# A change to a kernel

A Trainium2 kernel in raw Bass. Each change is traced through the code before it is run; then its result is given, and at the end why.

## The inputs

From the reference program:

~~~python
D_MODEL = 1024
BATCH = 1
SEQ = 512
DEPTH = 2
DEC_BATCH = 8
DEC_SEQ = 4
PAST_LEN = 2048
PAGE_SIZE = 128
MIX_WIDTH = D_MODEL
HEAD_DIM = 64
GLA_HEADS = 4
GLA_DV = (MIX_WIDTH // 2) // GLA_HEADS
GLA_DK = GLA_DV // 2
GLA_QK_W = GLA_HEADS * GLA_DK
GLA_V_W = GLA_HEADS * GLA_DV
GATE_RANK = 16
GATE_NORM = 16.0
GLA_CHUNK = 64
SWA_HEADS = (MIX_WIDTH - GLA_V_W) // HEAD_DIM
SWA_KV_HEADS = 2
SWA_GROUP = SWA_HEADS // SWA_KV_HEADS
SWA_Q_W = SWA_HEADS * HEAD_DIM
SWA_KV_W = SWA_KV_HEADS * HEAD_DIM
WINDOW = 128
ROT_DIM = HEAD_DIM // 4
ROPE_THETA = 500000.0
D_FF = 2816
EPS = 1e-6
IN_SPLITS = (GLA_QK_W, GLA_QK_W, GLA_V_W, GLA_V_W, GATE_RANK, SWA_Q_W, SWA_KV_W, SWA_KV_W)
IN_WIDTH = 2 * GLA_QK_W + 2 * GLA_V_W + GATE_RANK + SWA_Q_W + 2 * SWA_KV_W
kernel_name = 'hymba_gla_swa_macaron_step'
_drawn_inputs = setup_inputs
def setup_inputs(seed: int = 0) -> dict:
    key = jax.random.key(seed)
    ks = jax.random.split(key, 24)
    f32 = jnp.float32
    win_buf = min(WINDOW, PAST_LEN)
    def nrm(k, shape, scale):
        return jax.random.normal(k, shape, f32) * scale
    def gain(k, shape):
        return 1.0 + 0.02 * jax.random.normal(k, shape, f32)
    return {
        'x_prompt': nrm(ks[0], (BATCH, SEQ, D_MODEL), 1.0),
        'x_sample': nrm(ks[1], (DEC_BATCH, DEC_SEQ, D_MODEL), 1.0),
        'state_gla': nrm(ks[2], (DEPTH, DEC_BATCH, GLA_HEADS, GLA_DK, GLA_DV), 0.5),
        'cache_swa_k': nrm(ks[3], (DEPTH, DEC_BATCH, win_buf, SWA_KV_HEADS, HEAD_DIM), 1.0),
        'cache_swa_v': nrm(ks[4], (DEPTH, DEC_BATCH, win_buf, SWA_KV_HEADS, HEAD_DIM), 1.0),
        'norm_ffn1': gain(ks[5], (DEPTH, D_MODEL)),
        'w_ffn1_gu': nrm(ks[6], (DEPTH, D_MODEL, 2 * D_FF), D_MODEL ** -0.5),
        'w_ffn1_down': nrm(ks[7], (DEPTH, D_FF, D_MODEL), D_FF ** -0.5),
        'norm_mix': gain(ks[8], (DEPTH, D_MODEL)),
        'w_in': nrm(ks[9], (DEPTH, D_MODEL, IN_WIDTH), D_MODEL ** -0.5),
        'w_gate_up': nrm(ks[10], (DEPTH, GATE_RANK, GLA_QK_W), GATE_RANK ** -0.5),
        'b_gate': nrm(ks[11], (DEPTH, GLA_QK_W), 0.1),
        'gla_norm': gain(ks[12], (DEPTH, GLA_V_W)),
        'attn_sinks': nrm(ks[13], (DEPTH, SWA_HEADS), 0.5),
        'swa_norm': gain(ks[14], (DEPTH, SWA_Q_W)),
        'w_out': nrm(ks[15], (DEPTH, MIX_WIDTH, D_MODEL), MIX_WIDTH ** -0.5),
        'norm_ffn2': gain(ks[16], (DEPTH, D_MODEL)),
        'w_ffn2_gu': nrm(ks[17], (DEPTH, D_MODEL, 2 * D_FF), D_MODEL ** -0.5),
        'w_ffn2_down': nrm(ks[18], (DEPTH, D_FF, D_MODEL), D_FF ** -0.5),
        'norm_final': gain(ks[19], (D_MODEL,)),
    }
def setup_inputs(seed=0):
    import zlib
    import numpy as np
    out = dict(_drawn_inputs(seed))
    spreads = {}
    factors = {'norm_ffn1': 3.562,
     'gla_norm': 20.95,
     'attn_sinks': 4.601,
     'swa_norm': 12.931,
     'norm_ffn2': 6.334,
     'norm_final': 7.98}
    for name, (base, spread) in spreads.items():
        noise = np.random.default_rng([zlib.crc32(name.encode()), seed]).standard_normal(out[name].shape)
        drawn = base * np.exp(spread * noise) if base else spread * noise
        out[name] = __import__('jax').numpy.asarray(drawn.astype(out[name].dtype))
    for name, factor in factors.items():
        out[name] = (out[name] * factor).astype(out[name].dtype)
    return out
~~~

## The kernel

This version passes the check below. Parts that the changes do not touch are left out, as marked.

~~~python
from contextlib import ExitStack
import numpy as np
import concourse.bass as bass
from concourse import mybir
F32 = mybir.dt.float32
F32R = mybir.dt.float32r
I32 = mybir.dt.int32
ALU = mybir.AluOpType
ACT = mybir.ActivationFunctionType
AX_X = mybir.AxisListType.X
P = 128
D = 1024
DEPTH = 2
SEQ = 512
NB = 8
NT = 4
SAMP = NB * NT
T = SEQ + SAMP
TH = T // 2
KT = D // P
D_FF = 2816
FT = D_FF // P
# ... lines 23 to 32 left out
CH_FFN = CH_GU + KT * DN_CH
# ... lines 34 to 38 left out
CH_MIX = CH_IN + KT
CH_LAYER = 2 * CH_FFN + CH_MIX
CH_ALL = DEPTH * CH_LAYER
PLAIN = 4
NST = FT - PLAIN
KH = KT // 2
WB = KH * P
# ... lines 46 to 51 left out
SUMS = ["S1", "S3", "S2", "S4"]
# ... lines 53 to 56 left out
GU_PAIR = [0, 2, 1, 0, 2, 1, 0, 2]
# ... lines 58 to 118 left out
def trunk(nc, xT, x_park, stream, gains, lparams, wa2, cos_t, sin_t, swa_mask, samp_mask, gla_mask,
# ... lines 120 to 130 left out
    with ctx:
# ... lines 132 to 150 left out
        rs = sb("rs", [P, T])
        g_buf = sb("g_buf", [P, 2, T])
        a_buf = sb("a_buf", [P, 2, T])
        ssum = sb("ssum", [P, T])
# ... lines 155 to 217 left out
        ps = ctx.enter_context(nc.psum_tensor("ps", [P, 8, 512], F32))
        def pair(i):
            return ps[:, 2 * i:2 * i + 2, 0:TH]
        def halves(ap):
            return ap.rearrange("p (h n) -> p h n", h=2)
        def act_of(half, f):
            t = acts[half][:, f if half == 0 else FT - 1 - f, :, :]
            return t[:, 0, :], t[:, 1, :]
        def act_at(half, i, per, f0):
            t = acts[half][:, i * per + f0 if half == 0 else i * -per + (FT - 1 - f0), :, :]
            return t[:, 0, :], t[:, 1, :]
        def operand(ring, j):
            return ring[:, j // 2, j % 2 * WB:(j % 2 + 1) * WB]
        def source(op, v, half):
            if op in ("A11", "A12"):
# ... lines 233 to 239 stand in the diff
            i = 0 if op == "S3" else 1
# ... lines 241 to 246 stand in the diff
        def s_tile(u):
            return (g_buf, sq_buf)[u % 2][:, :, :].rearrange("p a n -> p (a n)")[:, 0:1024]
        def unit_rows(u):
            if u == len(UNITS):
                return [(g, slice(g * 512, g * 512 + WIN + SAMP)) for g in range(2)]
            return [(a, slice(a * 256 + (0 if UNITS[u][0] else WIN), (a + 1) * 256)) for a in range(4)]
        p_t = a_buf[:, :, :].rearrange("p a n -> p (a n)")
        def sq_tile(j):
            return (g_buf, sq_buf)[j // 2][:, j % 2, :]
# ... lines 256 to 260 left out
        def sem(name):
            return ctx.enter_context(nc.semaphore(name))
        raw_loaded = [sem(f"raw_loaded{i}") for i in range(RAW)]
        hi_ready = sem("hi_ready")
        lo_ready = sem("lo_ready")
        chunk_done = sem("chunk_done")
        gate_scaled = sem("gate_scaled")
# ... lines 268 to 273 stand in the diff
        op_high = sem("op_high")
        pool_low = sem("pool_low")
# ... lines 276 to 281 stand in the diff
        u3_made = sem("u3_made")
        right_made = sem("right_made")
        unit_out = sem("unit_out")
        b_step = sem("b_step")
        b_made = sem("b_made")
        b_high = sem("b_high")
        b_ready = sem("b_ready")
# ... lines 289 to 296 left out
        norm_root = sem("norm_root")
        rs_ready = sem("rs_ready")
# ... lines 299 to 317 left out
        first, last = m[m_names[0]].num, m[m_names[-1]].num
# ... lines 319 to 325 left out
        U3_LEAD = 1
        def x_count(l, p, n):
            return l * (3 * KT) + (p * KT + n + 1 + KT)
        def pair_loads(l, half, v, i=None):
            n = l * (NST * 16) + (half * NST // 2 + v // 2 + 1) * 16
            return n if i is None else n + i * 16
        block = ctx.enter_context(nc.Block())
        @block.sync
        def _(sp):
            def whole(l, p, c):
                n = l * PL_LAYER + p
                if n >= RAW:
                    sp.wait_ge(lo_ready, n + 1 - RAW)
                sp.dma_start(w_raw[:, p % RAW, :], stream[l * CH_LAYER + c]).then_inc(raw_loaded[p % RAW], 16)
            def block(l, half, v, name):
                part = 0 if name in ("A11", "A21") else WB
                src = l * CH_LAYER + half * (CH_FFN + CH_MIX) + 2 * (PLAIN + v) + (name[1] == "2")
                done = blk_loaded[name + "ab"[v % 2] if name == "A22" else name]
                sp.dma_start(source(name, v, half), stream[src, :, part:part + WB]).then_inc(done, 16)
            def after_sum(n, name):
                sp.wait_ge(sum_made, n * 4 + SUMS.index(name) + 1)
            def after_low(n, name):
                sp.wait_ge(pool_low, n * 5 + POOL_LOW.index(name) + 1)
            def unit_blocks(l, half, v):
# ... lines 350 to 358 stand in the diff
                    after_sum(n - 1, "S3")
                block(l, half, v, "A21")
                if v:
                    after_sum(n - 1, "S2")
                    after_low(n - 1, "A11")
                block(l, half, v, "A11")
                if v:
                    after_sum(n - 1, "S4")
                    after_low(n - 1, "A12")
                block(l, half, v, "A12")
            def ffn_half(l, half):
# ... lines 370 to 373 left out
                sp.wait_ge(h_ready, l * (3 * KT) + (half * 2 + 1) * KT)
                for n in range(KT):
                    sp.dma_start(x_park[:, n, :], xs[half][:, n, :]).then_inc(x_parked, 16)
                for v in range(1, NST):
# ... lines 378 to 381 left out
                for q in range(2):
                    sp.dma_start(w_raw[:, q, :], stream[l * CH_LAYER + c + q]).then_inc(raw_loaded[q], 16)
                whole(l, p + 2, c + 2)
                whole(l, p + 3, c + 3)
                sp.wait_ge(prod_done, unit(l, half, NST) * 7)
                sp.wait_ge(x_parked, (2 * l + half + 1) * KT * 16)
                for k in range(KT):
                    sp.dma_start(xs[1 - half][:, k, :], x_park[:, k, :]).then_inc(x_back, 16)
# ... lines 390 to 396 left out
            for n in range(KT):
                sp.wait_ge(y_ready, n + 1)
                sp.dma_start(y_d[:, n, :], x_end[:, n, :]).then_inc(y_stored, 16)
            sp.wait_ge(y_stored, KT * 16)
            sp.wait_ge(caches_moved, DEPTH * 32)
        @block.gpsimd
        def _(pool):
            pool.memset(ones[:, :], 1.0).then_inc(ones_set, 1)
            def low(l, p, i=None, per=0):
                n = l * PL_LAYER + (p + 1)
                pool.wait_ge(hi_ready, n if i is None else n + i * per)
                pool.tensor_tensor(w_lo[:, p % RING, :], w_raw[:, p % RAW, :], w_hi[:, p % RING, :].bitcast(F32),
                                   ALU.subtract).then_inc(lo_ready, 1)
            def unit_low(l, half, v, i=None):
                n = unit(l, half, v, i)
                for op in POOL_LOW:
                    j = OPS.index(op)
                    pool.wait_ge(op_high, n * 7 + (j + 1))
                    pool.tensor_tensor(operand(w_lo, j), source(op, v, half), operand(w_hi, j).bitcast(F32),
                                       ALU.subtract).then_inc(pool_low, 1)
# ... lines 417 to 434 left out
        def _(pe):
# ... lines 436 to 443 left out
            def model_tile(dst, chunk, slot, h, hb=None):
                pe.wait_ge(lo_ready, chunk + 1)
                for k in range(KT):
                    if hb is not None and k >= 5:
                        pe.wait_ge(h_ready, hb + (k + 1))
                    ins = product(dst, slot, k * P, h[:, 0, k, :], h[:, 1, k, :], k == 0, k == KT - 1)
                return ins
            def norm_sum(phase):
                pe.wait_ge(ssum_ready, phase + 1)
                square_sum(pair(3), ssum).then_inc(norm_summed, 1)
            def unit_product(half, v, op):
                right, at, fresh = PRODUCTS[op]
                j, r = OPS.index(op), RHS.index(right)
                hi, lo = operand(w_hi, j), operand(w_lo, j)
                for k in range(KH):
                    for w, x in ((hi, 0), (lo, 0), (hi, 1)):
                        ins = pe.matmul(bank(v, at), w[:, k * P:(k + 1) * P], rhs[half][:, k, x, r, :],
                                        start=fresh and k == 0 and w is hi and x == 0,
                                        stop=k == KH - 1 and x == 1, skip_group_check=not fresh)
                ins.then_inc(prod_done, 1)
            def window(l, half, v, i=None):
                n = unit(l, half, v, i)
                for op in OPS:
                    if op in POOL_LOW:
                        pe.wait_ge(pool_low, n * 5 + (POOL_LOW.index(op) + 1))
# ... lines 469 to 483 stand in the diff
                        pe.wait_ge(top_silu, n + 1)
                    unit_product(half, v, op)
            def ffn_half(l, half):
                ch = l * PL_LAYER + half * (PL_FFN + CH_MIX)
                fb = l * (2 * FT) + half * FT
                gb = l * (2 * PLAIN) + half * PLAIN
                hb = l * (3 * KT) + half * 2 * KT
                pe.wait_ge(h_ready, hb + 5)
# ... lines 492 to 498 stand in the diff
                        norm_sum(l * 3 + half * 2)
                pe.wait_ge(b_ready, l * (2 * KH) + (half + 1) * KH)
                window(l, half, 0)
                window(l, half, 1)
# ... lines 503 to 513 stand in the diff
                        at = t * DN_CH + c
                        pe.wait_ge(lo_ready, ch + (PL_GU + at + 1))
                        for k in range(c * KT, min(FT, (c + 1) * KT)):
                            if t == 0:
                                pe.wait_ge(act_ready, fb + (k + 1))
                            ins = product(pair(DOWN_PAIR[q]), at % RING, (k - c * KT) * P, *act_of(half, k),
                                          k == 0, k == FT - 1)
                        ins.then_inc(chunk_done, 1)
            def output_half(ch, half, n, dst):
                c = CH_IN + half * 4 + n // 2
                pe.wait_ge(lo_ready, ch + (c + 1))
                for k in range(4):
                    if n == 0:
                        pe.wait_ge(m["mix_ready"], half * 4 + k + 1)
                    ins = product(dst, c % RING, (n % 2 * 4 + k) * P, *mixed(half * 4 + k),
                                  k == 0, k == 3)
                ins.then_inc(chunk_done if n % 2 else m["in_done"], 1)
            def square_sum(dst, squares):
                for hf in range(2):
                    ins = pe.matmul(dst[:, hf, :], ones[:, :], squares[:, hf * TH:(hf + 1) * TH],
                                    start=True, stop=True)
                return ins
            def mixer(l):
                ch = l * PL_LAYER + PL_MIX
                hb = l * (3 * KT) + KT
                for pos, (step, i) in enumerate(STEPS):
                    if step == "in":
# ... lines 541 to 545 left out
                        dst = pair(job_pair(i))
# ... lines 547 to 554 left out
                        if name[0] == "z":
                            pr = int(name[1])
                            pe.wait_ge(m["loaded"], 16 * N_LOADS)
                            pe.wait_ge(m["in_used"], JOBS.index("a") + 1)
# ... lines 559 to 577 left out
                    elif step == "vstr":
                        pe.wait_ge(m["in_used"], 2)
                        pe.wait_ge(norm_root, l * 3 + 2)
                        for tb in range(5):
                            w = P if tb < 4 else SAMP
                            dst = ps[0:w, 6, tb * P:(tb + 1) * P] if tb < 4 else ps[0:w, 7, 0:P]
# ... lines 584 to 638 left out
                    elif step == "samp_t":
                        pe.wait_ge(m["normed"], len(UNITS) + 1)
                        pe.wait_ge(m["attn_out"], len(UNITS))
                        src = s_tile(0)
# ... lines 643 to 672 left out
                    elif step == "vtr":
# ... lines 674 to 681 left out
                        if i < 4:
                            pe.wait_ge(m["in_used"], JOBS.index(f"vG{i}") + 1)
# ... lines 684 to 711 left out
                    elif step == "o":
# ... lines 713 to 720 left out
                        for h in range(GH):
                            pr, hh = divmod(h, 2)
                            at, bank = pr * P, 6 + hh
# ... lines 724 to 807 left out
        def _(act):
            def high_part(l, p, freed=None):
# ... lines 810 to 812 left out
                else:
                    act.wait_ge(prod_done, freed)
                act.activation(w_hi[:, p % RING, :], w_raw[:, p % RAW, :], ACT.Copy).then_inc(hi_ready, 1)
            def square(l, p, n):
                act.wait_ge(x_ready, x_count(l, p, n))
                x, sq = (x_end if p == 2 else x_mid), (sq_buf if p == 1 else a_buf)
                dst = ssum[:, :] if n == 0 else sq[:, n % 2, :]
                act.activation(dst, x[:, n, :], ACT.Square).then_inc(sq_ready, 1)
            def root(phase):
                act.wait_ge(norm_summed, phase + 1)
                act.activation(halves(rs[:, :]), pair(3), ACT.Sqrt, bias=eps[:, :],
                               scale=1.0 / D).then_inc(norm_root, 1)
            def unit_high(l, half, v, op, i=None):
                n = unit(l, half, v, i)
                j = OPS.index(op)
                if v:
                    act.wait_ge(prod_done, n * 7 + (j + 1 - 7))
                else:
                    act.wait_ge(chunk_done, l * PL_LAYER + (half * (PL_FFN + CH_MIX) + PL_GU - RING + j // 2 + 1))
                if op[0] == "S":
                    done = {"S1": "S2", "S2": "S4"}.get(op, op)
                    act.wait_ge(sum_made, n * 4 + (SUMS.index(done) + 1))
                elif op == "A22":
                    act.wait_ge(blk_loaded["A22" + "ab"[v % 2]], pair_loads(l, half, v, i))
# ... lines 837 to 842 stand in the diff
            def rhs_high(l, half, j):
                act.wait_ge(b_made, l * (2 * KH) + (half * KH + j + 1))
                act.activation(rhs[half][:, j, 0, :, :], b_tmp[half][:, j % 2, 0:7, :], ACT.Copy).then_inc(b_high, 1)
            def window(l, half, v, last=False, i=None):
                n = unit(l, half, v, i)
                f = PLAIN + v
                pb = half * (PL_FFN + CH_MIX) + PL_GU
                def coming(op):
                    if not last:
                        unit_high(l, half, v + 1, op, i)
                def down_chunk(c, freed):
                    if last:
# ... lines 855 to 867 stand in the diff
                act.wait_ge(prod_done, n * 7 + 4)
                nf = l * (2 * FT) + (half * FT + f)
                act.wait_ge(a_made, nf if i is None else nf + i * 2)
                act.activation(g_buf[:, 0, 0:TH], bank(v, 0), ACT.Silu).then_inc(top_silu, 1)
                coming("A12")
                down_chunk(1, 4)
                coming("S4")
                act.wait_ge(t_made, n + 1)
                act.activation(g_buf[:, 0, TH:T], g_buf[:, 0, TH:T], ACT.Silu).then_inc(silu_done, 1)
                coming("S3")
                down_chunk(2, 6)
                coming("A22")
                down_chunk(3, 7)
            def ffn_half(l, half):
# ... lines 882 to 902 stand in the diff
                act.wait_ge(x_parked, l * (2 * KT * 16) + (half + 1) * (KT * 16))
                with act.Fori(0, (NST - 2) // 2) as i:
# ... lines 905 to 910 stand in the diff
                            high_part(l, pb + PL_GU + n * DN_CH + c + RING)
                    square(l, half * 2, n)
            def mixer(l):
                c0 = PL_MIX
                steps = [0]
                def link(ins):
# ... lines 917 to 919 left out
                for pos, (step, i) in enumerate(STEPS):
# ... lines 921 to 943 left out
                    elif step == "vstr":
                        act.wait_ge(m["vst_done"], 1)
                        act.activation(vs_tok[:, 0:4, :], ps[:, 6, :].rearrange("p (b n) -> p b n", b=4),
                                       ACT.Copy).then_inc(m["vst_out"], 1)
                        act.activation(vs_tok[0:SAMP, 4, :], ps[0:SAMP, 7, 0:P],
                                       ACT.Copy).then_inc(m["vst_out"], 1)
# ... lines 950 to 959 left out
                    elif step == "ptr":
# ... lines 961 to 964 left out
                        act.activation(p_t[:, 0:1024].rearrange("p (a n) -> p a n", a=4)[:, :, o:256],
                                       ps[:, 6:8, :].rearrange("p b n -> p (b n)")
                                       .rearrange("p (a n) -> p a n", a=4)[:, :, o:256],
                                       ACT.Copy).then_inc(m["pt_out"], 1)
                    elif step == "samp_t":
                        act.wait_ge(m["st_done"], 1)
                        act.wait_ge(m["pv_done"], len(UNITS))
                        act.activation(p_t[:, 0:256], ps[:, 6, 0:256], ACT.Copy).then_inc(m["st_out"], 1)
                        act.activation(p_t[0:SAMP, 256:512], ps[0:SAMP, 6, 256:512],
                                       ACT.Copy).then_inc(m["st_out"], 1)
                    elif step == "gatef":
                        z = (t1, shuf)[i]
                        act.wait_ge(m["in_used"], JOBS.index(f"z{i}") + 1)
# ... lines 978 to 989 left out
                    elif step == "vtr":
                        act.wait_ge(m["vtr_done"], i + 1)
                        if i < 4:
                            act.activation(v_tok[:, 0:4, i * P:(i + 1) * P],
                                           ps[:, 6 if i == 3 else 7, :].rearrange("p (b n) -> p b n", b=4),
                                           ACT.Copy).then_inc(m["v_out"], 1)
                        else:
                            act.activation(v_tok[0:SAMP, 4, :], ps[0:SAMP, 7, :],
                                           ACT.Copy).then_inc(m["v_out"], 1)
                    elif step == "kltr":
                        act.wait_ge(m["kltr_done"], i + 1)
                        if i < 2:
                            act.activation(klT[:, 0:4, i * P:(i + 1) * P],
                                           ps[:, 4 + i, :].rearrange("p (b n) -> p b n", b=4),
                                           ACT.Copy).then_inc(m["kl_out"], 1)
                        else:
                            act.activation(klT[0:SAMP, 4, :], ps[0:SAMP, 4, 0:2 * P],
                                           ACT.Copy).then_inc(m["kl_out"], 1)
# ... lines 1008 to 1014 left out
                    elif step == "silu":
                        act.wait_ge(m["in_used"], JOBS.index(f"rG{i}") + 1)
# ... lines 1017 to 1030 left out
                    elif step in ("smix", "gmix"):
                        k = i + (4 if step == "gmix" else 0)
                        act.wait_ge(m["mix_made"], k + 1)
                        src = qS[:, i, :] if step == "smix" else a_buf[:, i % 2, :]
                        act.activation(mixed(k)[0], src, ACT.Copy).then_inc(m["mix_high"], 1)
# ... lines 1036 to 1075 left out
            for n in range(KT):
                if n % 2 == 0:
                    q = n // 2
                    act.wait_ge(raw_loaded[q % RAW], (q // RAW + 1) * 16)
                    act.activation(w_hi[:, q, :], w_raw[:, q % RAW, :], ACT.Copy).then_inc(hi_ready, 1)
                dst = ssum[:, :] if n == 0 else a_buf[:, n % 2, :]
# ... lines 1082 to 1084 left out
                act.activation(dst, x_end[:, n, :], ACT.Square).then_inc(sq_ready, 1)
# ... lines 1086 to 1094 left out
        def _(dve):
            def rope_swap():
                return [8 + i if i < 8 else i - 8 if i < 16 else i for i in range(32)]
            def new_h(n, gain, step, squares, x, h, sq):
                dve.tensor_scalar(h[:, 0, n, :], x[:, n, :], gain, None, ALU.mult).then_inc(h_step, 1)
                k = n + max(n - 2, 0) + 1
                dve.wait_ge(h_step, step + k)
                dve.scalar_tensor_tensor(out=h[:, 1, n, :], in0=x[:, n, :], scalar=gain,
                                         in1=h[:, 0, n, :].bitcast(F32), op0=ALU.mult,
                                         op1=ALU.subtract).then_inc(h_ready, 1)
# ... lines 1105 to 1109 left out
            def add_square(n, squares, out_sem, sq):
                dve.wait_ge(sq_ready, squares)
                dve.tensor_tensor(ssum[:, :], ssum[:, :], sq[:, n % 2, :], ALU.add).then_inc(out_sem, 1)
            def scale_ready(phase):
                dve.wait_ge(norm_root, phase + 1)
                dve.reciprocal(rs[:, :], rs[:, :]).then_inc(rs_ready, 1)
            def boundary(l, p, evacuate):
                x, h, sq = ((x_mid, h_mid, a_buf), (x_mid, h_mid, sq_buf), (x_end, h_end, a_buf))[p]
                for n in range(KT):
                    evacuate(n)
                    dve.wait_ge(x_ready, x_count(l, p, n))
                    if n == 0:
                        dve.wait_ge(lp_loaded, l * 16 + 32)
                    new_h(n, lp[:, LG + p * KT + n:LG + p * KT + n + 1], l * (3 * B_STEPS) + (p + 1) * B_STEPS,
# ... lines 1124 to 1153 stand in the diff
                dve.wait_ge(op_high, n * 7 + (j + 1))
                dve.tensor_tensor(operand(w_lo, j), source(op, v, half), operand(w_hi, j).bitcast(F32),
                                  ALU.subtract).then_inc(dve_low, 1)
            def plain_gate(l, half, f):
                dve.wait_ge(chunk_done, l * PL_LAYER + (half * (PL_FFN + CH_MIX) + 2 * f + 1))
                if f:
                    dve.wait_ge(a_made, l * (2 * FT) + (half * FT + f))
                dve.tensor_tensor(halves(g_buf[:, 0, :]), pair(GU_PAIR[2 * f]), halves(rs[:, :]),
# ... lines 1162 to 1190 stand in the diff
                dve.wait_ge(b_step, n + 4)
                dve.tensor_tensor(b[:, 4, :], b[:, 2, :], b[:, 3, :], ALU.add).then_inc(b_step, 1)
                dve.wait_ge(b_step, n + 5)
                dve.tensor_tensor(b[:, 6, :], b[:, 1, :], b[:, 4, :], ALU.subtract).then_inc(b_made, 1)
            def rhs_low(l, half, j):
                dve.wait_ge(b_high, l * (2 * KH) + (half * KH + j + 1))
                dve.tensor_tensor(rhs[half][:, j, 1, :, :], b_tmp[half][:, j % 2, 0:7, :],
                                  rhs[half][:, j, 0, :, :].bitcast(F32), ALU.subtract).then_inc(b_ready, 1)
# ... lines 1199 to 1205 stand in the diff
                n = unit(l, half, v, i)
                f = PLAIN + v
                na = l * (2 * FT) + (half * FT + f)
                if i is not None:
# ... lines 1210 to 1228 stand in the diff
                if not last:
                    unit_low(l, half, v + 1, "S1", i)
                    unit_low(l, half, v + 1, "S2", i)
                dve.wait_ge(prod_done, n * 7 + 5)
                dve.wait_ge(v_made, n + 1)
                dve.wait_ge(a_made, na)
                dve.tensor_tensor(g_buf[:, 0, TH:T], bank(v, 2), ssum[:, 0:TH], ALU.subtract).then_inc(t_made, 1)
                dve.wait_ge(prod_done, n * 7 + 6)
                if v:
# ... lines 1238 to 1246 stand in the diff
                dve.wait_ge(rs_ready, l * 3 + (half * 2 + 1))
                if half == 0:
                    dve.wait_ge(lp_loaded, l * 16 + 32)
# ... lines 1250 to 1279 stand in the diff
                    for v in (1, 2):
# ... lines 1281 to 1288 stand in the diff
                    x = xs[1 - half]
                    dve.scalar_tensor_tensor(out=halves(x[:, n, :]), in0=pair(DOWN_PAIR[n % 4]), scalar=0.5,
                                             in1=halves(x[:, n, :]), op0=ALU.mult,
                                             op1=ALU.add).then_inc(x_ready, 1)
                boundary(l, half * 2, evacuate)
            def mixer(l):
                cb = l * PL_LAYER + PL_MIX
# ... lines 1296 to 1300 left out
                def stats(u, src, mask, n, w, o, sink):
                    s = s_tile(u).rearrange("p (a n) -> p a n", a=n)[:, :, o:o + w]
                    dve.scalar_tensor_tensor(out=s, in0=src, scalar=HD ** -0.5,
                                             in1=mask.unsqueeze(1).to_broadcast([P, n, w]),
                                             op0=ALU.mult, op1=ALU.add).then_inc(m["masked"], 1)
# ... lines 1306 to 1309 left out
                    dve.tensor_tensor(q[:, 8:8 + n], q[:, 4:4 + n], lp[:, SK + sink:SK + sink + n],
                                      ALU.add).then_inc(m["statted"], 1)
# ... lines 1312 to 1316 left out
                def low_part(k, full):
# ... lines 1318 to 1321 left out
                    dve.tensor_tensor(lo, full, hi.bitcast(F32),
                                      ALU.subtract).then_inc(m["mix_ready"], 1)
                def klm_mask(b):
                    if b >= 2:
                        dve.wait_ge(m["gkv_done"], b - 1)
                    dve.tensor_scalar(klm[0:SAMP, b % 2, :], klT[0:SAMP, 4, :], bm[0:SAMP, b:b + 1], None,
                                      ALU.mult).then_inc(m["klm_made"], 1)
                for pos, (step, i) in enumerate(STEPS):
# ... lines 1330 to 1333 left out
                    elif step == "norm":
                        scale_ready(l * 3 + 1)
                        dve.wait_ge(rs_ready, l * 3 + 2)
# ... lines 1337 to 1340 left out
                    elif step == "evac":
                        name = JOBS[i]
                        src = pair(job_pair(i))
                        if name[:3] == "out":
                            n = int(name[3])
                            out_done(0, n)
                            dve.tensor_tensor(halves(x_mid[:, n, :]), src, halves(x_mid[:, n, :]),
                                              ALU.add).then_inc(m["in_used"], 1)
                            continue
                        if name[0] == "z":
                            pr = int(name[1])
                            dve.wait_ge(m["in_done"], pr + 1)
                            dve.tensor_scalar(halves((t1, shuf)[pr][:, :]), src, lp[:, BG + pr:BG + pr + 1],
                                              None, ALU.add).then_inc(m["in_used"], 1)
                            continue
                        c = in_chunk(name) + (1 if name == "a" else 0)
                        dst = {"kS": kS, "vS": vS, "a": aT}.get(name)
                        if dst is None:
                            t = {"kG": kG, "qG": qG, "vG": vG, "rG": rG, "qS": qS}[name[:2]]
                            dst = t[:, int(name[2]), :]
                        else:
                            dst = dst[:, :]
# ... lines 1363 to 1365 left out
                    elif step == "rope":
# ... lines 1367 to 1372 left out
                        dve.tensor_tensor(t, t, shuf[:, :], ALU.add).then_inc(m["roped"], 1)
                        dve.wait_ge(m["roped"], i + 1)
                    elif step == "samp_q":
                        src = qS[:, :, SEQ:T].rearrange("p j (b t) -> p j b t", t=NT)
# ... lines 1377 to 1380 left out
                    elif step == "score":
# ... lines 1382 to 1388 left out
                        src = ps[:, 4:6, :].rearrange("p b n -> p (b n)").rearrange("p (a n) -> p a n", a=4)
# ... lines 1390 to 1567 left out
    half = HD // 8
# ... lines 1569 to 1599 left out
        for half, n in enumerate(("1", "2")):
# ... lines 1601 to 1675 left out
~~~

## The check

Each version is built for the chip and then run in the instruction-level simulator with its race detector on. The run must end, and the outputs must be finite and agree with the reference within bounds. A version can fail by a data race, a semaphore race, a deadlock, NaN or inf, wrong values, a read of memory that it has not written, or a refusal by the build. The simulator fills memory that was never written with NaN and refuses most reads of bytes that still belong to an earlier tile.

## Change 1, to the kernel above

~~~diff
--- before.py
+++ after.py
@@ -233,7 +233,7 @@
                 return w_raw[:, 0, 0:WB] if op == "A11" else w_raw[:, 0, WB:2 * WB]
             if op in ("A21", "A22"):
                 if op == "A22" and v % 2:
-                    return rs[:, 0:WB]
+                    return g_buf[:, 1, 0:WB]
                 return w_raw[:, 1, 0:WB] if op == "A21" else w_raw[:, 1, WB:2 * WB]
             if op in ("S1", "S2"):
                 return ps[:, 6 if op == "S1" else 7, 0:WB]
@@ -241,6 +241,8 @@
             return s_tmp0[half][:, i, 0:WB] if v == 0 else s_tmp[i][:, :]
         def bank(v, i):
             return ps[:, v % 2 * 3 + i, 0:TH]
+        def both(v):
+            return ps[:, v % 2 * 3:v % 2 * 3 + 2, 0:TH]
         def unit(l, half, v, i=None):
             n = l * (2 * NST) + (half * NST + v)
             return n if i is None else n + i * 2
@@ -268,6 +270,7 @@
         silu_done = sem("silu_done")
         up_used = sem("up_used")
         a_made = sem("a_made")
+        act_high = sem("act_high")
         act_ready = sem("act_ready")
         blk_loaded = {b: sem("loaded_" + b) for b in ("A11", "A12", "A21", "A22a", "A22b")}
         sum_made = sem("sum_made")
@@ -276,6 +279,9 @@
         dve_low = sem("dve_low")
         prod_done = sem("prod_done")
         copied = sem("copied")
+        staged = sem("staged")
+        rs_spread = sem("rs_spread")
+        w_made = sem("w_made")
         v_made = sem("v_made")
         top_silu = sem("top_silu")
         t_made = sem("t_made")
@@ -350,9 +356,7 @@
                 n = unit(l, half, v)
                 if v == 0:
                     sp.wait_ge(lo_ready, l * PL_LAYER + half * (PL_FFN + CH_MIX) + PL_GU)
-                elif v == 1:
-                    sp.wait_ge(up_used, (2 * l + half + 1) * PLAIN)
-                else:
+                elif v >= 2:
                     after_low(n - 2, "A22")
                 block(l, half, v, "A22")
                 if v:
@@ -469,15 +473,14 @@
                     else:
                         pe.wait_ge(dve_low, n * 2 + (1 if op == "S1" else 2))
                     if op == "A11":
-                        if v < 2:
+                        if v == 0:
                             pe.wait_ge(gate_scaled, l * (2 * PLAIN) + (half + 1) * PLAIN)
-                            pe.wait_ge(up_used, l * (2 * PLAIN) + ((half + 1) * PLAIN - 1 + v))
-                        else:
-                            pe.wait_ge(unit_out, n - 1)
+                        na = l * (2 * FT) + (half * FT + PLAIN + v - 1)
+                        pe.wait_ge(act_ready, na if i is None else na + i * 2)
                     elif op == "A12":
-                        pe.wait_ge(copied, n * 2 + 1)
+                        pe.wait_ge(copied, n + 1)
                     elif op == "S4":
-                        pe.wait_ge(copied, n * 2 + 2)
+                        pe.wait_ge(w_made, n + 1)
                     elif op == "S3":
                         pe.wait_ge(v_made, n + 1)
                     elif op == "A22":
@@ -492,7 +495,7 @@
                 for q in range(PL_GU):
                     if q >= 3:
                         f, up = divmod(q - 3, 2)
-                        pe.wait_ge(up_used if up else gate_scaled, gb + (f + 1))
+                        pe.wait_ge(act_ready if up else gate_scaled, (fb if up else gb) + (f + 1))
                     model_tile(pair(GU_PAIR[q]), ch + q, q % RING, hs[half],
                                hb if q == 0 else None).then_inc(chunk_done, 1)
                     if q == 0:
@@ -503,11 +506,10 @@
                 with pe.Fori(0, (NST - 2) // 2) as i:
                     for v in (2, 3):
                         window(l, half, v, i)
-                n = unit(l, half, NST)
                 for t in range(KT):
                     q = t % 4
                     if t < 4:
-                        pe.wait_ge(unit_out, n - 1 if t < 2 else n)
+                        pe.wait_ge(act_ready, fb + (FT - 1 if t < 2 else FT))
                     else:
                         pe.wait_ge(x_ready, x_count(l, half * 2, t - 4))
                     for c in range(DN_CH):
@@ -837,6 +839,27 @@
                 else:
                     act.wait_ge(blk_loaded[op], n * 16 + 16)
                 act.activation(operand(w_hi, j), source(op, v, half), ACT.Copy).then_inc(op_high, 1)
+            def act_part(l, half, f, src, dst, i=None):
+                n = l * (2 * FT) + (half * FT + f + 1)
+                act.wait_ge(a_made, n if i is None else n + i * 2)
+                act.activation(halves(dst[0]), src, ACT.Copy).then_inc(act_high, 1)
+            def plain_part(l, half, f):
+                act_part(l, half, f, pair(GU_PAIR[2 * f + 1]), act_of(half, f))
+            def stage(l, half, v, i=None):
+                n = unit(l, half, v, i)
+                act.wait_ge(blk_loaded["A22" + "ab"[v % 2]], pair_loads(l, half, v, i))
+                if v == 0:
+                    act.wait_ge(b_made, l * (2 * KH) + (half + 1) * KH)
+                else:
+                    act.wait_ge(dve_low, n * 2 - 1)
+                act.activation(ps[:, 6, 0:WB], source("A22", v, half), ACT.Copy).then_inc(staged, 1)
+                act.wait_ge(blk_loaded["A11"], n * 16 + 16)
+                if v:
+                    act.wait_ge(dve_low, n * 2)
+                act.activation(ps[:, 7, 0:WB], source("A11", v, half), ACT.Copy).then_inc(staged, 1)
+            def spread(phase):
+                act.wait_ge(rs_ready, phase + 1)
+                act.activation(pair(3), halves(rs[:, :]), ACT.Copy).then_inc(rs_spread, 1)
             def plain_silu(l, half, f):
                 act.wait_ge(gate_scaled, l * (2 * PLAIN) + (half * PLAIN + f + 1))
                 act.activation(g_buf[:, 0, :], g_buf[:, 0, :], ACT.Silu).then_inc(silu_done, 1)
@@ -855,13 +878,17 @@
                         high_part(l, pb + c, n * 7 + freed)
                 if v == 0:
                     unit_high(l, half, 0, "A22")
+                if not last:
+                    stage(l, half, v + 1, i)
+                if v == 0:
+                    plain_part(l, half, PLAIN - 1)
+                else:
+                    act_part(l, half, f - 1, both(v - 1),
+                             act_at(half, i, 2, f - 1) if i is not None else act_of(half, f - 1), i)
                 act.wait_ge(prod_done, n * 7 + 1)
                 act.wait_ge(u3_made, n + U3_LEAD)
                 act.activation(a_buf[:, 1, 0:TH], bank(v, 0), ACT.Copy).then_inc(copied, 1)
                 coming("A11")
-                act.wait_ge(prod_done, n * 7 + 2)
-                act.wait_ge(right_made, n + U3_LEAD)
-                act.activation(a_buf[:, 1, TH:T], bank(v, 2), ACT.Copy).then_inc(copied, 1)
                 coming("S1")
                 down_chunk(0, 2)
                 coming("S2")
@@ -882,21 +909,26 @@
                 pb = half * (PL_FFN + CH_MIX)
                 high_part(l, pb + 4)
                 root(l * 3 + half * 2)
+                spread(l * 3 + half * 2)
                 plain_silu(l, half, 0)
                 rhs_high(l, half, 0)
+                plain_part(l, half, 0)
                 high_part(l, pb + 5)
                 rhs_high(l, half, 1)
+                plain_silu(l, half, 1)
                 high_part(l, pb + 6)
-                plain_silu(l, half, 1)
+                plain_part(l, half, 1)
                 rhs_high(l, half, 2)
-                rhs_high(l, half, 3)
                 high_part(l, pb + 7)
                 unit_high(l, half, 0, "A11")
                 plain_silu(l, half, 2)
+                rhs_high(l, half, 3)
+                plain_part(l, half, 2)
+                stage(l, half, 0)
+                unit_high(l, half, 0, "A12")
                 unit_high(l, half, 0, "S1")
+                plain_silu(l, half, 3)
                 unit_high(l, half, 0, "S2")
-                unit_high(l, half, 0, "A12")
-                plain_silu(l, half, 3)
                 unit_high(l, half, 0, "S4")
                 unit_high(l, half, 0, "S3")
                 window(l, half, 0)
@@ -905,6 +937,7 @@
                     for v in (1, 2):
                         window(l, half, v, i=i)
                 window(l, half, NST - 1, last=True)
+                act_part(l, half, FT - 1, both(NST - 1), act_of(half, FT - 1))
                 for n in range(KT):
                     for c in range(DN_CH):
                         if l * PL_LAYER + pb + PL_GU + n * DN_CH + c + RING < DEPTH * PL_LAYER:
@@ -1124,30 +1157,25 @@
                           l * (3 * KT) + (p + 1) * KT, x, h, sq)
             def unit_sum(l, half, v, name, i=None):
                 n = unit(l, half, v, i)
-                ops = {"S1": ("A21", "A22"), "S3": ("A21", "A11"), "S2": ("S1", "A11"), "S4": ("S2", "A12")}[name]
                 if name == "S1":
                     dve.wait_ge(blk_loaded["A21"], n * 16 + 16)
-                    dve.wait_ge(blk_loaded["A22" + "ab"[v % 2]], pair_loads(l, half, v, i))
-                    if v == 0:
-                        dve.wait_ge(norm_root, l * 3 + (half * 2 + 1))
-                    else:
-                        dve.wait_ge(sum_made, n * 4)
-                        dve.wait_ge(dve_low, n * 2)
+                    dve.wait_ge(staged, n * 2 + 1)
+                    first, second = ps[:, 6, 0:WB], source("A21", v, half)
                 elif name == "S3":
-                    dve.wait_ge(blk_loaded["A11"], n * 16 + 16)
+                    dve.wait_ge(staged, n * 2 + 2)
                     if v == 1:
                         dve.wait_ge(chunk_done, l * PL_LAYER + (half * (PL_FFN + CH_MIX) + PL_GU))
                     if v >= 2:
                         dve.wait_ge(pool_low, n * 5 + (POOL_LOW.index("S3") + 1 - 5))
+                    first, second = ps[:, 7, 0:WB], source("A21", v, half)
                 elif name == "S2":
-                    if v:
-                        dve.wait_ge(dve_low, n * 2)
-                    dve.wait_ge(sum_made, n * 4 + (SUMS.index("S1") + 1))
+                    dve.wait_ge(sum_made, n * 4 + (SUMS.index("S3") + 1))
+                    first, second = ps[:, 6, 0:WB], source("A11", v, half)
                 else:
                     dve.wait_ge(blk_loaded["A12"], n * 16 + 16)
                     dve.wait_ge(sum_made, n * 4 + (SUMS.index("S2") + 1))
-                dve.tensor_tensor(source(name, v, half), source(ops[0], v, half), source(ops[1], v, half),
-                                  ALU.add).then_inc(sum_made, 1)
+                    first, second = ps[:, 7, 0:WB], source("A12", v, half)
+                dve.tensor_tensor(source(name, v, half), first, second, ALU.add).then_inc(sum_made, 1)
             def unit_low(l, half, v, op, i=None):
                 n = unit(l, half, v, i)
                 j = OPS.index(op)
@@ -1162,29 +1190,32 @@
                                   ALU.mult).then_inc(gate_scaled, 1)
             def plain_up(l, half, f):
                 dve.wait_ge(chunk_done, l * PL_LAYER + (half * (PL_FFN + CH_MIX) + 2 * f + 2))
-                dve.tensor_tensor(halves(g_buf[:, 1, :]), pair(GU_PAIR[2 * f + 1]), halves(rs[:, :]),
-                                  ALU.mult).then_inc(up_used, 1)
+                up = pair(GU_PAIR[2 * f + 1])
+                dve.tensor_tensor(up, up, halves(rs[:, :]), ALU.mult).then_inc(up_used, 1)
                 dve.wait_ge(up_used, l * (2 * PLAIN) + (half * PLAIN + f + 1))
-            def act_full(l, half, f, dst, i=None):
+                act_full(l, half, f, up)
+            def plain_low(l, half, f):
+                act_low(l, half, f, pair(GU_PAIR[2 * f + 1]), act_of(half, f))
+            def act_full(l, half, f, up, i=None):
                 n = l * (2 * FT) + (half * FT + f + 1)
                 dve.wait_ge(silu_done, n if i is None else n + i * 2)
-                if f:
-                    dve.wait_ge(act_ready, n - 1 if i is None else n - 1 + i * 2)
-                dve.tensor_tensor(dst[0], g_buf[:, 0, :], g_buf[:, 1, :], ALU.mult)
-                dve.tensor_tensor(a_buf[:, 0, :], g_buf[:, 0, :], g_buf[:, 1, :], ALU.mult).then_inc(a_made, 1)
-            def act_low(l, half, f, dst, i=None):
+                dve.tensor_tensor(up, up, halves(g_buf[:, 0, :]), ALU.mult).then_inc(a_made, 1)
+            def act_low(l, half, f, src, dst, i=None):
                 n = l * (2 * FT) + (half * FT + f + 1)
-                dve.wait_ge(a_made, n if i is None else n + i * 2)
-                dve.tensor_tensor(dst[1], a_buf[:, 0, :], dst[0].bitcast(F32), ALU.subtract).then_inc(act_ready, 1)
+                dve.wait_ge(act_high, n if i is None else n + i * 2)
+                dve.tensor_tensor(halves(dst[1]), src, halves(dst[0].bitcast(F32)),
+                                  ALU.subtract).then_inc(act_ready, 1)
             def rhs_full(l, half, j):
                 b = b_tmp[half][:, j % 2, :, :]
                 n = l * (KH * 5 * 2) + (half * KH + j) * 5
-                if j >= 2:
+                if j == 0:
+                    dve.wait_ge(rs_spread, l * 2 + half + 1)
+                elif j >= 2:
                     dve.wait_ge(b_ready, l * (2 * KH) + (half * KH + j - 1))
                 gain = lp[:, LG1:LG1 + KT] if half == 0 else lp[:, LG + KT:LG + 2 * KT]
                 for k, dst in ((j, b[:, 0:8:7, :]), (j + KH, b[:, 1:3, :])):
                     dve.scalar_tensor_tensor(out=dst, in0=halves(xs[half][:, k, :]), scalar=gain[:, k:k + 1],
-                                             in1=halves(rs[:, :]), op0=ALU.mult, op1=ALU.mult).then_inc(b_step, 1)
+                                             in1=pair(3), op0=ALU.mult, op1=ALU.mult).then_inc(b_step, 1)
                 dve.wait_ge(b_step, n + 2)
                 dve.tensor_tensor(b[:, 3, :], b[:, 0, :], b[:, 7, :], ALU.subtract).then_inc(b_step, 1)
                 dve.tensor_tensor(b[:, 5, :], b[:, 7, :], b[:, 2, :], ALU.subtract).then_inc(b_step, 1)
@@ -1199,7 +1230,7 @@
             def left_up(l, half, v, i=None):
                 n = unit(l, half, v, i)
                 dve.wait_ge(prod_done, n * 7 + 7)
-                dve.tensor_tensor(g_buf[:, 1, 0:TH], bank(v, 0), ssum[:, TH:T], ALU.add).then_inc(unit_out, 1)
+                dve.tensor_tensor(bank(v, 0), bank(v, 0), ssum[:, TH:T], ALU.add).then_inc(unit_out, 1)
                 dve.wait_ge(unit_out, n + 1)
                 dve.wait_ge(right_made, n + 1 + U3_LEAD)
             def window(l, half, v, last=False, i=None):
@@ -1210,19 +1241,23 @@
                     na = na + i * 2
                 if v == 0:
                     plain_up(l, half, PLAIN - 1)
+                    src, dst = pair(GU_PAIR[2 * PLAIN - 1]), act_of(half, f - 1)
                 else:
                     left_up(l, half, v - 1, i)
-                dst = act_at(half, i, 2, f - 1) if i is not None else act_of(half, f - 1)
-                act_full(l, half, f - 1, dst, i)
+                    src, dst = both(v - 1), act_at(half, i, 2, f - 1) if i is not None else act_of(half, f - 1)
+                    act_full(l, half, f - 1, src, i)
                 if not last:
                     unit_sum(l, half, v + 1, "S1", i)
                     unit_sum(l, half, v + 1, "S3", i)
-                act_low(l, half, f - 1, dst, i)
+                act_low(l, half, f - 1, src, dst, i)
                 if not last:
                     unit_sum(l, half, v + 1, "S2", i)
                     unit_sum(l, half, v + 1, "S4", i)
+                dve.wait_ge(prod_done, n * 7 + 2)
+                dve.wait_ge(copied, n + 1)
+                dve.wait_ge(right_made, n + U3_LEAD)
+                dve.tensor_tensor(a_buf[:, 1, TH:T], bank(v, 2), a_buf[:, 1, 0:TH], ALU.add).then_inc(w_made, 1)
                 dve.wait_ge(prod_done, n * 7 + 3)
-                dve.wait_ge(copied, n * 2 + 1)
                 if v:
                     dve.wait_ge(t_made, n)
                 dve.tensor_tensor(ssum[:, 0:TH], bank(v, 1), a_buf[:, 1, 0:TH], ALU.subtract).then_inc(v_made, 1)
@@ -1238,9 +1273,8 @@
                     dve.wait_ge(unit_out, n)
                 dve.tensor_tensor(ssum[:, TH:T], bank(v, 1), a_buf[:, 1, 0:TH], ALU.subtract).then_inc(u3_made, 1)
                 dve.wait_ge(u3_made, n + 1 + U3_LEAD)
-                dve.wait_ge(copied, n * 2 + 2)
-                dve.tensor_tensor(g_buf[:, 1, TH:T], ssum[:, TH:T], a_buf[:, 1, TH:T],
-                                  ALU.subtract).then_inc(right_made, 1)
+                dve.wait_ge(w_made, n + 1)
+                dve.tensor_tensor(bank(v, 1), bank(v, 1), a_buf[:, 1, TH:T], ALU.subtract).then_inc(right_made, 1)
             def ffn_half(l, half):
                 cb = l * PL_LAYER + half * (PL_FFN + CH_MIX)
                 scale_ready(l * 3 + half * 2)
@@ -1250,30 +1284,25 @@
                 plain_gate(l, half, 0)
                 rhs_full(l, half, 0)
                 plain_up(l, half, 0)
-                act_full(l, half, 0, act_of(half, 0))
                 rhs_full(l, half, 1)
+                plain_gate(l, half, 1)
                 rhs_low(l, half, 0)
-                act_low(l, half, 0, act_of(half, 0))
-                plain_gate(l, half, 1)
+                plain_low(l, half, 0)
+                rhs_low(l, half, 1)
+                plain_up(l, half, 1)
                 rhs_full(l, half, 2)
-                rhs_low(l, half, 1)
+                plain_low(l, half, 1)
+                plain_gate(l, half, 2)
+                rhs_low(l, half, 2)
                 rhs_full(l, half, 3)
-                rhs_low(l, half, 2)
-                plain_up(l, half, 1)
-                act_full(l, half, 1, act_of(half, 1))
+                plain_up(l, half, 2)
+                plain_low(l, half, 2)
                 rhs_low(l, half, 3)
-                act_low(l, half, 1, act_of(half, 1))
-                plain_gate(l, half, 2)
-                unit_sum(l, half, 0, "S1")
-                unit_sum(l, half, 0, "S3")
-                unit_sum(l, half, 0, "S2")
-                unit_sum(l, half, 0, "S4")
+                for name in SUMS:
+                    unit_sum(l, half, 0, name)
+                plain_gate(l, half, 3)
                 unit_low(l, half, 0, "S1")
-                plain_up(l, half, 2)
-                act_full(l, half, 2, act_of(half, 2))
                 unit_low(l, half, 0, "S2")
-                act_low(l, half, 2, act_of(half, 2))
-                plain_gate(l, half, 3)
                 window(l, half, 0)
                 dve.wait_ge(x_parked, l * (2 * KT * 16) + (half + 1) * (KT * 16))
                 with dve.Fori(0, (NST - 2) // 2) as i:
@@ -1281,8 +1310,8 @@
                         window(l, half, v, i=i)
                 window(l, half, NST - 1, last=True)
                 left_up(l, half, NST - 1)
-                act_full(l, half, FT - 1, act_of(half, FT - 1))
-                act_low(l, half, FT - 1, act_of(half, FT - 1))
+                act_full(l, half, FT - 1, both(NST - 1))
+                act_low(l, half, FT - 1, both(NST - 1), act_of(half, FT - 1))
                 dve.wait_ge(x_back, l * (2 * KT * 16) + (half + 1) * (KT * 16))
                 def evacuate(n):
                     dve.wait_ge(chunk_done, cb + (PL_GU + DN_CH * (n + 1)))
~~~

### Trace

**Step 1, the diff in order.**
- `source`: odd A22 moves from `rs` to `g_buf[:, 1, 0:WB]`. `both(v)` names banks 0-1 or 3-4.
- New semaphores: `act_high`, `staged`, `rs_spread`, `w_made`.
- SP: the v == 1 wait on `up_used` goes.
- PE window: A11 waits on `act_ready`, A12 on `copied` n+1, S4 on `w_made`. Gate/up tiles and down tiles wait on `act_ready`.
- ACT: adds `act_part`, `plain_part`, `stage` (writes banks 6, 7) and `spread` (writes `pair(3)`). The window loses its second copy. The prologue is reordered, and `unit_high` A12 now stands before S1.
- DVE: sums read PSUM staging, up products stay in PSUM, the W sum is added, `right_made` writes `bank(v, 1)`, and the prologue is reordered.

**Step 2, sizes and operands.** WB = 4*128 = 512, and `g_buf[:, 1, :]` has 544 columns, so it fits. Each bank holds 512 fp32, so `ps[:, 6, 0:WB]` is a full bank. S1 takes ps6 and A21, S3 takes ps7 and A21, S2 takes ps6 and A11, S4 takes ps7 and A12: one PSUM input each. The PSUM page says a second one reads as zeros on VectorE. `act_full` has PSUM in0 and SBUF in1. `right_made` reads bank 1 and `a_buf`. All are legal.

**Step 3, does the algebra survive?** Old right half: (bank1 - copy0) - bank2. New: W = bank2 + copy0, then bank1 - W. Same value. Old gate*up with up = raw*rs; new `up` is scaled in place and then multiplied by the gate. Same value. S1 lands in ps6, S3 reads ps7 before S2 overwrites it (`sum_made` S3 is awaited), and S4 reads ps7 = S2. Nothing is lost.

**Step 4, banks 6 and 7.** `spread` waits `rs_ready` phase+1 and writes `pair(3)`. `rhs_full(0)` waits `rs_spread` l*2+half+1. `stage(0)` waits `b_made` for all KH = 4, so every reader of `pair(3)` has finished. For a later unit n, ps6 waits `dve_low` 2n-1 (S1 of unit n-1) and ps7 waits 2n (S2). Both counts match.

**Step 5, PE reuse of banks.** q=4 waits `act_ready` 1 for pair 2 (up 0), q=6 waits 2 for pair 0 (up 1), q=7 waits `gate_scaled` 3 for pair 2. Unit 0 waits `act_ready` 3, freeing pair 1 and with it bank 2. Unit 1 waits 4, freeing pair 2. Unit 2 waits 5, which is f=4, unit 0. The last down tiles wait 21 and 22. These close.

**Step 6, does the prologue deadlock?** Half 0, first layer.
- ACT: high 4, root, spread, silu 0, rhs_high 0, part 0, high 5, rhs_high 1, silu 1, high 6, part 1, rhs_high 2, high 7, A11, silu 2, rhs_high 3, part 2, stage.

Each wait between the two queues names something earlier on the other queue. No cycle appears.

**Step 7, SP's lost wait.** A22 of unit 1 goes into `g_buf[:, 1]`. Unit 0 first waits `lo_ready` for all 8 chunks. High part 7 on ACT follows chunk 4's completion, which (q=3) needs `gate_scaled` 1 from DVE, after the mixer. Plain ups no longer touch `g_buf[:, 1]`. The visible users are ordered.

**Step 8, the moved `unit_high` of A12.** Every call ends in `.then_inc(op_high, 1)` on one counter, and readers wait by position: `dve.wait_ge(op_high, n * 7 + (j + 1))` with `j = OPS.index(op)`. Does the new call order match OPS? The OPS line is left out, so its order has to come from the printed code.
- In the ACT window the calls run A11, S1, S2, A12, S4, S3, A22.
- The old prologue also ran A11, S1, S2, A12, S4, S3.
- The pool waits `op_high` n*7+j+1 for A12. If A12 had j=1, the passing order would let S1's increment release the read of A12's half.
- Bank 0 is copied after product 1 and passed to Silu after product 4; A12 waits for that first copy, and products 2 and 3 land in banks 2 and 1. A12 is product 4.
- `down_chunk(0, 2)` follows `coming("S1")`, and `down_chunk(1, 4)` follows `coming("A12")`.

So OPS is A11, S1, S2, A12, S4, S3, A22, with S1 at j=1, S2 at j=2, A12 at j=3. The diff does not alter it.

**Step 9, unit 0 with numbers (n=0).** New ACT order: A11 makes `op_high` 1, A12 makes it 2, S1 makes it 3, then `plain_silu(l, half, 3)`, then S2 makes it 4, S4 5, S3 6, A22 7.
- DVE `unit_low(0, "S1")` waits for 2, which A12's increment meets. S1's copy into `operand(w_hi, 1)` may still be running or not begun.
- DVE `unit_low(0, "S2")` waits for 3, met by S1. S2's copy into `operand(w_hi, 2)` comes only after silu 3.

Does another wait order them? Between the sums and these reads DVE has only `plain_gate(3)`: `chunk_done` 7 and `a_made` 3. Neither depends on S1's or S2's high copy. `sum_made` runs from DVE to ACT, the wrong way. Nothing orders ACT's write against DVE's read of `w_hi`.

**Step 10, consequences further on.** PE's S1 waits `dve_low` 1 and S2 waits 2; those used to imply the high copy, and for unit 0 no longer do. ACT `stage(1)` writes ps6 and ps7 later in its own queue. Pool A12 waits for 4 and gets more than it needs. From unit 1 on, `coming` keeps OPS order, and at each unit's end the count is 7 again, so the fault is limited to unit 0 of each half. The values read could be an older chunk's high part, giving a wrong low part, but the unordered access comes first. All `op_high` increments are in order on one engine, so it is no semaphore race.

**Step 11, remaining window.** `act_part` waits `a_made`, `act_low` waits `act_high`; `w_made` waits `copied` n+1 and prior `right_made`; S4 writes to bank 2 only after `w_made`. The loop index adds 2 per trip in each. These hold.

**Step 12, weighing.** The one fault found is the `op_high` ordinal mismatch in the prologue. It is present on every schedule as missing order, and for S2 the Silu makes real overlap or a stale read very likely. The forecast is a race on `w_hi` between ACT's S1/S2 high copy and DVE's `unit_low`, in the first FFN half. The remaining doubt is the unseen OPS line.

Verdict before the run: it fails with a data race (chance of passing: 6 in 100).

### Result

The version failed with a data race.

~~~text
PsumBankConflict: PSUM bank conflict (core 0): DVE READ(ps) and the earlier Activation READ(ps) both use PSUM bank 6, partitions 0-31, and nothing orders them: the earlier instruction is Activation instruction #45 and engine DVE is only synchronized with Activation instructions through #44.
Prior Instruction I-13487 : ACT Activation wait:S[sum_made]>=3 out=[dt.float32r@w_hi_64_set+512:[[4096, 128], [1, 512]]] in=[dt.float32@ps_set+3072:[[4096, 128], [1, 512]], 0, 1, 0] func=ActivationFunctionType.Copy  update:S[op_high]++1
Current Instruction I-15794 : DVE TensorTensor wait:S[op_high]>=2 out=[dt.float32r@w_lo_66_set+512:[[4096, 128], [1, 512]]] in=[dt.float32@ps_set+3072:[[4096, 128], [1, 512]], dt.float32@w_hi_64_set+512:[[4096, 128], [1, 512]]] op=AluOpType.subtract  update:S[dve_low]++1
~~~

## Trying a fix

Step 9 found this fault: `wait:S[op_high]>=2` is met by A12's early increment, so Activation #45, S1's copy into `w_hi`, stays unordered. The message reports both engines' reads of PSUM bank 6. Restoring the ordinals needs A12 after S2.

~~~diff
--- before.py
+++ after.py
@@ -926,8 +926,8 @@
                 plain_part(l, half, 2)
                 stage(l, half, 0)
-                unit_high(l, half, 0, "A12")
                 unit_high(l, half, 0, "S1")
                 plain_silu(l, half, 3)
                 unit_high(l, half, 0, "S2")
+                unit_high(l, half, 0, "A12")
                 unit_high(l, half, 0, "S4")
                 unit_high(l, half, 0, "S3")
~~~

The prologue now increments `op_high` for A11, S1, S2, A12, S4, S3, so counts 2 and 3 cover the S1 and S2 copies that DVE reads. A12 reaches count 4, as the Pool side expects. `plain_silu(l, half, 3)` needs only `plain_gate(l, half, 3)`, which precedes both lows, so no cycle appears. The main risk is a second fault in the staging banks or left-out aliases that the first one hid; a pass is likely. Chance of passing: 83 in 100.

The patched version passed the check.

The pass confirms that with A12 behind S2 both `op_high` waits of unit 0 are met by their own copies, and that no second fault shows in the check; the patched version was not run on a chip. The patch cures the fault by restoring the order, with no added wait. It gives up only the change's early place for A12's copy. The printed `coming` calls already keep the order, so no other place needs mending.

## Why change 1 failed

The deciding rule is in the code: a wait on a shared counter names a count, not the call that raised it, so the increments must come in OPS order. Before the change the prologue issued S1 and S2 ahead of A12, which protected both subtractions.

A chip could be harmed too (not run): the Trainium skill's PSUM page gives `PSUM_COLLISION` and wrong data for overlapping ScalarE and VectorE reads of one bank and quadrant, and a DVE read ahead of the copy would take stale `w_hi` values.

The trace in hindsight. Step 9 decided it, with step 8 supplying the order; both hold. Steps 9 and 12 named only the `w_hi` write against DVE's read, while the checker reported the same two instructions for their reads of bank 6, which the trace did not mention. Step 8 inferred OPS from call order because its line is left out. The message settles j = 1 for S1, and the pass of the patched version agrees with A12 after S2. Step 5 named the wrong down tiles: the waits on 21 and 22 stand under `if t < 4`, so they belong to the first four down tiles and not to the last; the fault does not turn on this. Step 7's `high_part` wait also rested on left-out lines; the patched version shows no fault there.

To carry over. When calls that increment one shared counter are reordered, recount what each increment brings the counter to and compare it with every wait computed from a fixed position such as `OPS.index(op)`. Where the operands lie in PSUM, check one engine's reads against another engine's reads of the same bank and quadrant as well.
